# A change to a kernel

A Trainium2 kernel in Tile for eight cores. Each change is traced through the code before it is run; then its result is given, and at the end why.

## The inputs

From the reference program:

~~~python
D_MODEL = 2048
BATCH = 1
SEQ = 256
DEPTH = 2
MLA_HEADS = 8
MLA_Q_LORA = 512
MLA_KV_LORA = 512
MLA_NOPE = 128
MLA_ROPE = 64
MLA_V = 128
MLA_QK = MLA_NOPE + MLA_ROPE
MLSTM_HEADS = 4
MLSTM_DK = 128
MLSTM_DV = 256
MLSTM_CHUNK = 128
CONV_WIDTH = 4
FORGET_BIAS = 3.0
DIL_HEADS = 16
DIL_HEAD_DIM = 128
DIL_PATTERNS = ((128, 1), (512, 4), (2048, 16))
DIL_BLOCK = 128
Q_BLOCK = 128
D_FF = 4 * D_MODEL
ROPE_THETA = 10000.0
NORM_EPS = 1e-6
N_EVEN = (DEPTH + 1) // 2
N_ODD = DEPTH // 2
EVEN_SPLIT_SIZES = (MLA_Q_LORA, MLA_KV_LORA, MLA_ROPE, 2 * MLSTM_HEADS * MLSTM_DK,
                    MLSTM_HEADS * MLSTM_DV, MLSTM_HEADS, MLSTM_HEADS, MLSTM_HEADS * MLSTM_DV)
EVEN_IN = sum(EVEN_SPLIT_SIZES)
EVEN_MIX = MLA_HEADS * MLA_V + MLSTM_HEADS * MLSTM_DV
ODD_MIX = DIL_HEADS * DIL_HEAD_DIM
kernel_name = 'hybrid_mla_mlstm_dilated_trunk'
_drawn_inputs = setup_float32
def setup_float32(seed: int = 0) -> dict:
    key = jax.random.key(0)
    ks = jax.random.split(key, 18)
    f32 = jnp.float32
    res = (2 * DEPTH) ** -0.5
    def dense(k, shape, fan_in, gain=1.0):
        return jax.random.normal(k, shape, f32) * (gain * fan_in ** -0.5)
    def norm_gain(k, shape):
        return 1.0 + 0.05 * jax.random.normal(k, shape, f32)
    return {
        'x': jax.random.normal(ks[0], (BATCH, SEQ, D_MODEL), f32),
        'norm_mix': norm_gain(ks[1], (DEPTH, D_MODEL)),
        'norm_mlp': norm_gain(ks[2], (DEPTH, D_MODEL)),
        'ev_w_in': dense(ks[3], (N_EVEN, D_MODEL, EVEN_IN), D_MODEL),
        'mla_q_norm': norm_gain(ks[4], (N_EVEN, MLA_Q_LORA)),
        'mla_w_uq': dense(ks[5], (N_EVEN, MLA_Q_LORA, MLA_HEADS * MLA_QK), MLA_Q_LORA),
        'mla_kv_norm': norm_gain(ks[6], (N_EVEN, MLA_KV_LORA)),
        'mla_w_ukv': dense(ks[7], (N_EVEN, MLA_KV_LORA, MLA_HEADS * (MLA_NOPE + MLA_V)), MLA_KV_LORA),
        'mlstm_conv_w': dense(ks[8], (N_EVEN, CONV_WIDTH, 2 * MLSTM_HEADS * MLSTM_DK), CONV_WIDTH),
        'mlstm_conv_b': 0.01 * jax.random.normal(ks[9], (N_EVEN, 2 * MLSTM_HEADS * MLSTM_DK), f32),
        'mlstm_b_i': 0.1 * jax.random.normal(ks[10], (N_EVEN, MLSTM_HEADS), f32),
        'mlstm_b_f': FORGET_BIAS + 0.1 * jax.random.normal(ks[11], (N_EVEN, MLSTM_HEADS), f32),
        'ev_w_out': dense(ks[12], (N_EVEN, EVEN_MIX, D_MODEL), EVEN_MIX, res),
        'od_w_qkv': dense(ks[13], (N_ODD, D_MODEL, 3 * ODD_MIX), D_MODEL),
        'od_w_out': dense(ks[14], (N_ODD, ODD_MIX, D_MODEL), ODD_MIX, res),
        'mlp_w1': dense(ks[15], (DEPTH, D_MODEL, D_FF), D_MODEL),
        'mlp_w2': dense(ks[16], (DEPTH, D_FF, D_MODEL), D_FF, res),
        'norm_final': norm_gain(ks[17], (D_MODEL,)),
    }
def setup_float32(seed=0):
    import zlib
    import numpy as np
    out = dict(_drawn_inputs(seed))
    spreads = {}
    factors = {'norm_mix': 4.209,
     'mla_q_norm': 8.0,
     'mla_kv_norm': 8.0,
     'mlstm_conv_b': 200.0,
     'mlstm_b_i': 24.712,
     'mlstm_b_f': 64.0}
    for name, (base, spread) in spreads.items():
        noise = np.random.default_rng([zlib.crc32(name.encode()), seed]).standard_normal(out[name].shape)
        drawn = base * np.exp(spread * noise) if base else spread * noise
        out[name] = __import__('jax').numpy.asarray(drawn.astype(out[name].dtype))
    for name, factor in factors.items():
        out[name] = (out[name] * factor).astype(out[name].dtype)
    return out
def setup_inputs():
    return {k: jnp.asarray(v).astype(jnp.bfloat16) for k, v in setup_float32(0).items()}
~~~

## The kernel

This version passes the check below. Parts that the changes do not touch are left out, as marked.

~~~python
import numpy as np
import concourse.bass as bass
from concourse import mybir
BF = mybir.dt.bfloat16
F32 = mybir.dt.float32
F32R = mybir.dt.float32r
AF = mybir.ActivationFunctionType
OP = mybir.AluOpType
AX = mybir.AxisListType
GROUPS = [list(range(8))]
EPS = 1e-6
NEG = -1e30
def input_shard_spec():
    ax = ("core_a", "core_b", "hbm")
    return {
        "mla_w_uq": (None, None, ax),
        "mla_w_ukv": (None, None, ax),
        "ev_w_out": (None, None, ax),
        "od_w_out": (None, None, ax),
        "mlp_w1": (None, None, ax),
        "mlp_w2": (None, ax, None),
    }
def _tables():
    pos = np.arange(256, dtype=np.float32)
    def cs(d):
        half = d // 2
        inv = 10000.0 ** (-np.arange(half, dtype=np.float32) * 2.0 / d)
        ang = pos[:, None] * inv[None, :].astype(np.float32)
        return np.cos(ang), np.sin(ang)
# ... lines 30 to 43 left out
    def lg(c):
        return np.where(c > 0, np.log(np.maximum(c, 1e-9)) * sc, NEG)
# ... lines 46 to 48 left out
    def __init__(self, srcs):
        self.srcs, self.chunks, self.ids, self.arrival, self.uses = srcs, [], [], None, 2
    def tile(self, k, o, n=128):
        return self.chunks[k // 8][:, (k % 8) * 256 + o:(k % 8) * 256 + o + n]
class Plan:
    def __init__(self, slots):
        self.now, self.cost, self.dma = 11.0, 0.0, 10.0
        self.slots, self.count, self.free = slots, 0, set()
        self.procs, self.events, self.loads, self.emit_load = [], {}, [], None
    def spawn(self, gen, prio):
        self.procs.append([gen, self.now, prio, None])
    def fire(self, name):
        self.events[name] = self.now + self.cost
    def release(self, ids):
        self.free.update(ids)
    def used(self, w):
        w.uses -= 1
        if w.uses == 0:
            self.release(w.ids)
    def pump(self):
        while self.loads:
            w = self.loads[0]
            n = len(w.srcs)
            if any(i >= 0 and i not in self.free for i in range(self.count - self.slots, self.count - self.slots + n)):
                return
            w.ids = list(range(self.count, self.count + n))
            self.count += n
            self.emit_load(w)
            self.dma = max(self.dma, self.now) + 1.6 * n
            w.arrival = self.dma + 2.0
            self.loads.pop(0)
    def _ready(self, p):
        need = p[3]
        if need is None:
            return p[1]
        if isinstance(need, Weights):
            return None if need.arrival is None else max(p[1], need.arrival)
        if all(e in self.events for e in need):
            return max([p[1]] + [self.events[e] for e in need])
        return None
# ... lines 89 to 106 left out
def kernel(tc, ins, outs):
    nc = tc.nc
    SYNC = mybir.DependencyInfo(mybir.DependencyClass.Sync, mybir.DependencyReason.DATA)
# ... lines 110 to 114 left out
    with ExitStack() as es:
# ... lines 116 to 119 left out
        plan = Plan(24)
        recent = []
        def wdma(o, i, cost=1.5):
            ins_ = nc.sync.dma_start(out=o, in_=i)
            acc_ = 0.0
            for prev, c_ in reversed(recent):
                if acc_ >= 2.4:
                    tc.add_manual_dep(ins_.ins, prev.ins.name, SYNC, reason="pace weight loads")
                    break
                acc_ += c_
            recent.append((ins_, cost))
            return ins_
        def chunk():
            return wp.tile([128, 2048], BF, name="wch", tag="wch", bufs=plan.slots)
# ... lines 134 to 137 left out
        pv_ = nc.vector.partition_id()
# ... lines 139 to 141 left out
        def wcols(off, n):
            return win[:, bass.ds(off, n)].rearrange("(k p) n -> p k n", p=128)
        def k16(t):
            return t[:].rearrange("p (k n) -> p k n", k=16)
        def rows(ap):
            return ap.rearrange("o (k p) -> (o k) p", p=128)
        xn = [chunk() for h in range(2)]
        wA_ = [chunk() for _ in range(5)]
        wA = [k16(t) for t in wA_]
        G0 = cst.tile([24, 128], BF, name="G0")
        G = cst.tile([18, 128], BF, name="G")
        wkg = cst.tile([128, 16, 72], BF, name="wkg")
        T = cst.tile([128, 640], F32, name="T")
        wuq = cst.tile([128, 4, 192], BF, name="wuq")
        wukv = cst.tile([128, 4, 256], BF, name="wukv")
        xs = cst.tile([128, 2, 256], BF, name="xs")
        bif = cst.tile([128, 8], BF, name="bif")
# ... lines 159 to 162 left out
        wact = cst.tile([128, 1], F32, name="wact")
        wz = cst.tile([128, 512], BF, name="wz")
        nc.vector.memset(wz[:], 0.0)
        nc.scalar.activation(wact[:], wz[:, 0:1], AF.Exp)
        wdma(wA[0], wcols(pid * 128, 128), 2.9)
        wdma(xn[1][:], x[128:256, :])
        wdma(wkg[:, :, 0:64], win[:, 1024:1088].rearrange("(k p) n -> p k n", p=128), 1.4)
        wdma(wkg[:, :, 64:72], win[:, 3136:3144].rearrange("(k p) n -> p k n", p=128), 0.9)
        nc.scalar.dma_start(out=G[8:12, :], in_=ins["mlstm_conv_w"][0, :, bass.ds(pa_ // 2 * 128, 128)])
        nc.scalar.dma_start(out=G[12:16, :], in_=ins["mlstm_conv_w"][0, :, bass.ds(pa_ // 2 * 128 + 512, 128)])
        nc.scalar.dma_start(out=G[16:17, :], in_=ins["mlstm_conv_b"][0:1, bass.ds(pa_ // 2 * 128, 128)])
        nc.scalar.dma_start(out=G[17:18, :], in_=ins["mlstm_conv_b"][0:1, bass.ds(pa_ // 2 * 128 + 512, 128)])
        wdma(wuq[:], ins["mla_w_uq"][0].rearrange("(k p) n -> p k n", p=128), 1.1)
        wdma(wukv[:], ins["mla_w_ukv"][0].rearrange("(k p) n -> p k n", p=128), 0.8)
        wdma(T[:, 0:128], tab[:, 0:128], 0.2)
        wdma(wA[1], wcols(hd * 128 + 1088, 128), 2.9)
        wdma(wA[2], wcols(hd * 128 + 1600, 128), 2.9)
        wdma(wA[4], wcols(pid * 128 + 2112, 128), 2.9)
        wdma(wA[3], wcols(pid * 128 + 3144, 128), 2.9)
        wdma(xs[:], x[:, c256].rearrange("(h t) n -> t h n", t=128), 0.4)
        wdma(T[:, 128:640], tab[:, 128:640], 0.8)
        hT = [k16(chunk()) for h in range(2)]
        plan.count = 9
        plan.dma = 35.0
        def emit_load(w):
            for src in w.srcs:
                t = chunk()
                for j in range(2):
                    wdma(t[:, j * 1024:(j + 1) * 1024].rearrange("p (k n) -> p k n", k=4),
                         src[j * 512:(j + 1) * 512, :].rearrange("(k p) n -> p k n", p=128), 0.8)
                w.chunks.append(t)
        plan.emit_load = emit_load
        def load_cols(src):
            w = Weights([src[i * 1024:(i + 1) * 1024, :] for i in range(src.shape[0] // 1024)])
            plan.loads.append(w)
            return w
        wo0 = load_cols(ins["ev_w_out"][0])
        w1 = [load_cols(ins["mlp_w1"][0][:, j * 256:(j + 1) * 256]) for j in range(4)]
        w2 = [load_cols(ins["mlp_w2"][0][:, j * 256:(j + 1) * 256]) for j in range(8)]
        wq = [load_cols(ins["od_w_qkv"][0][:, bass.ds(pid * 256 + t * 2048, 256)]) for t in range(3)]
        wo1 = load_cols(ins["od_w_out"][0])
        w1b = [load_cols(ins["mlp_w1"][1][:, j * 256:(j + 1) * 256]) for j in range(4)]
        w2b = [load_cols(ins["mlp_w2"][1][:, j * 256:(j + 1) * 256]) for j in range(8)]
        idf = cst.tile([128, 128], F32, name="idf")
        nc.gpsimd.memset(idf[:], 0.0)
        nc.gpsimd.affine_select(out=idf[:], in_=idf[:], compare_op=OP.not_equal, fill=1.0, base=0,
                                pattern=[[-1, 128]], channel_multiplier=1)
        nc.gpsimd.dma_start(out=G[0:2, :], in_=rows(ins["norm_mlp"][0:1, c256g]))
        nc.gpsimd.dma_start(out=G[2:4, :], in_=rows(ins["norm_mix"][1:2, c256g]))
        nc.gpsimd.dma_start(out=G[4:6, :], in_=rows(ins["norm_mlp"][1:2, c256g]))
        nc.gpsimd.dma_start(out=G[6:8, :], in_=ins["norm_final"][c256g].rearrange("(k p) -> k p", p=128))
        nc.gpsimd.dma_start(out=bif[:, 0:4], in_=ins["mlstm_b_i"][0:1, :].to_broadcast([128, 4]))
        nc.gpsimd.dma_start(out=bif[:, 4:8], in_=ins["mlstm_b_f"][0:1, :].to_broadcast([128, 4]))
        idb = cst.tile([128, 128], BF, name="idb")
        nc.vector.tensor_copy(idb[:], idf[:])
        mhalf = cst.tile([128, 2], F32, name="mhalf")
        nc.vector.memset(mhalf[:], -0.5)
        onesf = cst.tile([128, 1], F32, name="onesf")
        nc.vector.memset(onesf[:], 1.0)
        onesb = cst.tile([128, 1], BF, name="onesb")
        nc.vector.memset(onesb[:], 1.0)
        nones = cst.tile([128, 128], F32, name="nones")
        nc.gpsimd.memset(nones[:], -1.0)
        ntriu = cst.tile([128, 128], F32, name="ntriu")
        nc.gpsimd.affine_select(out=ntriu[:], in_=nones[:], compare_op=OP.is_ge, fill=0.0, base=0,
                                pattern=[[1, 128]], channel_multiplier=-1)
        masks = cst.tile([128, 384], BF, name="masks")
        nc.gpsimd.memset(masks[:, 0:128], 0.0)
        nc.gpsimd.affine_select(out=masks[:, 0:128], in_=masks[:, 0:128], compare_op=OP.is_ge, fill=NEG, base=0,
                                pattern=[[-1, 128]], channel_multiplier=1)
        mcaus, moff, mdiag = masks[:, 0:128], masks[:, 128:256], masks[:, 256:384]
        def mla_tab(h):
            return T[:, h * 64:h * 64 + 32], T[:, h * 64 + 32:h * 64 + 64]
        def dil_tab(h):
            return T[:, 128 + h * 128:192 + h * 128], T[:, 192 + h * 128:256 + h * 128]
        def mm(o, lhsT, rhs, start, stop):
            plan.cost += rhs.shape[-1] * 0.52e-3 + {BF: 0.0, F32R: 0.06}.get(rhs.dtype, rhs.shape[-1] * 0.52e-3 + 0.1)
            return nc.tensor.matmul(o, lhsT=lhsT, rhs=rhs, start=start, stop=stop)
        def transpose(o, i, ident):
            plan.cost += i.shape[0] * 0.6e-3
            return nc.tensor.transpose(o, i, ident)
        def acc(name):
            return pp.tile([128, 512], F32, name=name, tag="acc")
        def tps(name):
            return pp.tile([128, 512], F32, name=name, tag="tps")
        def tpsb(name):
            return pp.tile([128, 1024], BF, name=name, tag="tps")
        def col(name, n=1, dt=F32, bufs=4):
            return act.tile([128, n], dt, name=name, tag=name, bufs=bufs)
        wps = tps("warm")
        for i in range(7):
            mm(wps[:], lhsT=wz[:, 0:128], rhs=wz[:], start=True, stop=True)
        g = cst.tile([128, 42], F32, name="g")
        gps = tpsb("gps")
        nc.tensor.transpose(gps[:, 0:24], G0[:], idb[0:24, 0:24])
        nc.vector.tensor_copy(g[:, 0:24], gps[:, 0:24])
        gq = cst.tile([128, 1], F32, name="gq")
        nc.vector.tensor_copy(gq[:], g[:, bass.ds(pv_ + 16, 1)])
        def late_gains():
            gps = tpsb("gps")
            nc.tensor.transpose(gps[:, 0:18], G[:], idb[0:18, 0:18])
            nc.vector.tensor_copy(g[:, 24:42], gps[:, 0:18])
        biff = cst.tile([128, 2], F32, name="biff")
        def late_bias():
            nc.vector.tensor_copy(biff[:], bif[:].rearrange("p (a h) -> p a h", a=2)[:, :, bass.ds(pv_ // 2, 1)].rearrange("p a o -> p (a o)"))
        def rsqrt_mean(dst, ssq, n):
            nc.vector.tensor_scalar(out=dst, in0=ssq, scalar1=1.0 / n, scalar2=EPS, op0=OP.mult, op1=OP.add)
            nc.gpsimd.tensor_tensor(out=dst, in0=dst, in1=mhalf[:, 0:dst.shape[1]], op=OP.pow)
        def bcast_row(c, name):
            ps = tps("bcps")
            mm(ps[:, 0:128], lhsT=c.to_broadcast([128, 128]), rhs=idf[:], start=True, stop=True)
            r = act.tile([128, 128], F32, name=name, tag=name)
            nc.scalar.copy(r[:], ps[:, 0:128])
            return r
        def bc(ap, shape):
            return ap.unsqueeze(1).to_broadcast(shape)
        def exchange(h, dst, src, gather=True):
            if dst.dtype == BF:
                dst, src = dst.bitcast(F32), src.bitcast(F32)
            with tc.collective(replica_groups=GROUPS, shared_outs=[dst], sems=1, stream=f"h{h}") as cc:
                (s,) = cc.sems
                if gather:
                    cc.remote_dma_broadcast_einops(dst, src, remote_sem=s, repeat="R p f -> S p R f")
                else:
                    cc.remote_dma_broadcast_einops(dst, src, remote_sem=s, rearrange="R p S f -> S p R f")
                cc.wait_inc(s, 16, acquire=[dst])
        def ev_tile(h, n):
            return act.tile([128, 8, n], BF, name=f"ev{h}", tag=f"ev{h}", bufs=2)
        def mine_tile(h, n):
            return act.tile([128, n], BF, name=f"mine{h}", tag=f"mine{h}", bufs=2)
        def stat_into(mine, n, sqs):
            ps = tps("stps")
            for i, sq in enumerate(sqs):
                mm(ps[:, 0:1], lhsT=sq, rhs=onesb[:], start=i == 0, stop=i == len(sqs) - 1)
            nc.vector.tensor_copy(mine[:, n:n + 2].bitcast(F32), ps[:, 0:1])
        def stats_of(ev, n):
            return ev[:, :, n:n + 2].bitcast(F32).rearrange("p r o -> p (r o)")
        r2_, krr, rs0, rsb0, evc, kr_nat, lo_ = {}, {}, {}, {}, {}, {}, {}
        qkraw = cst.tile([128, 2, 3 + 256], F32R, name="qkraw")
        nc.vector.memset(qkraw[:, :, 0:3].bitcast(F32), 0.0)
        dcw = cst.tile([128, 8, 128], F32R, name="dcw")
        wuqr = cst.tile([128, 4, 192], F32R, name="wuqr")
        wukvr = cst.tile([128, 4, 256], F32R, name="wukvr")
        lfs = cst.tile([128, 2], F32, name="lfs")
        lft = cst.tile([128, 2, 2], F32, name="lft")
        gts = cst.tile([128, 2, 2], F32, name="gts")
        kTm = cst.tile([128, 256], BF, name="kTm")
        vm = cst.tile([128, 2, 128], BF, name="vm")
        og, qTm, rhsA = {}, {}, {}
        qkT_, qkrT_ = {}, {}
        va = cst.tile([128, 2, 128], BF, name="va")
        kTd = cst.tile([128, 2, 256], BF, name="kTd")
        vd = cst.tile([128, 2, 256], BF, name="vd")
        minem, xres = {}, {}
        def do_in(h):
            lo = act.tile([128, 16, 128], BF, name="lo", tag=f"mp{h}", bufs=1)
            t = hT[h]
            lo_[h] = lo
            for i in range(2):
                ps = tpsb("xtp")
                for k in range(8):
                    transpose(ps[:, k * 128:(k + 1) * 128], xn[h][:, (8 * i + k) * 128:(8 * i + k + 1) * 128], idb[:])
                tr = act.tile([128, 8, 128], F32, name="tr", tag="tr")
                s_ = slice(8 * i, 8 * i + 8)
                nc.vector.tensor_tensor(out=tr[:], in0=ps[:].rearrange("p (k t) -> p k t", k=8),
                                        in1=g[:, s_].unsqueeze(2).to_broadcast([128, 8, 128]), op=OP.mult)
                nc.scalar.copy(t[:, s_, :], tr[:])
                (nc.gpsimd if i == 0 else nc.vector).tensor_tensor(out=lo[:, s_, :], in0=tr[:], in1=t[:, s_, :], op=OP.subtract)
        def do_c(h):
            ps1 = acc("ps1")
            for i, src in enumerate((hT[h], lo_[h])):
                for k in range(16):
                    mm(ps1[:, 0:128], lhsT=wA[0][:, k], rhs=src[:, k], start=i == 0 and k == 0, stop=i == 1 and k == 15)
            mine = act.tile([128, 130], F32R, name=f"minec{h}", tag=f"minec{h}", bufs=1)
            sq = act.tile([128, 128], F32, name="sqc", tag="dg")
            nc.scalar.activation(sq[:], ps1[:, 0:128], AF.Square)
            nc.vector.tensor_scalar(out=mine[:, 0:128], in0=ps1[:, 0:128], scalar1=gq[:], scalar2=None, op0=OP.mult)
            sps = tps("stps")
            mm(sps[:, 0:1], lhsT=sq[:], rhs=onesf[:], start=True, stop=True)
            nc.vector.tensor_copy(mine[:, 128:130], sps[:, 0:1].to_broadcast([128, 2]))
            ev = act.tile([128, 8, 130], F32R, name=f"evc{h}", tag=f"ev{h}", bufs=2)
            exchange(h, ev[:], mine[:])
            evc[h] = ev
            plan.fire(f"c{h}")
        def do_stat(h):
            ssq = col("ssq")
            sqx = act.tile([128, 2048], BF, name="sqj", tag="tr")
            nc.scalar.activation(sqx[:], xn[h][:], AF.Square, accum_out=ssq[:])
            rs = col("rs0")
            rsqrt_mean(rs[:], ssq[:], 2048.0)
            rs0[h] = rs
            r2 = col("r2")
            nc.vector.tensor_scalar(out=r2[:], in0=rs[:], scalar1=rs[:], scalar2=1.0 / 512.0, op0=OP.mult, op1=OP.mult)
            r2_[h] = r2
        def do_kg(h):
            ps2 = tps("gkr")
            for i, src in enumerate((hT[h], lo_[h])):
                for k in range(16):
                    mm(ps2[:, 0:72], lhsT=src[:, k], rhs=wkg[:, k], start=i == 0 and k == 0, stop=i == 1 and k == 15)
            nc.vector.scalar_tensor_tensor(
                out=gts[:, :, h:h + 1],
                in0=ps2[:, 64:72].rearrange("p (a n) -> p a n", a=2)[:, :, bass.ds(pv_ // 2, 1)],
                scalar=rs0[h][:], in1=biff[:].unsqueeze(2), op0=OP.mult, op1=OP.add)
            kr = act.tile([128, 64], F32, name="kr", tag="kr")
            nc.vector.tensor_scalar(out=kr[:], in0=ps2[:, 0:64], scalar1=rs0[h][:], scalar2=None, op0=OP.mult)
            kr2 = kr[:].rearrange("p (a n) -> p a n", a=2)
            cos, sin = mla_tab(h)
            ka = act.tile([128, 2, 32], F32, name="ka", tag="ra")
            kb = act.tile([128, 2, 32], F32, name="kb", tag="rb")
            ko = act.tile([128, 64], F32, name="ko", tag="ko")
            nc.vector.tensor_tensor(out=ka[:], in0=kr2, in1=bc(cos, [128, 2, 32]), op=OP.mult)
            nc.vector.tensor_tensor(out=kb[:], in0=kr2, in1=bc(sin, [128, 2, 32]), op=OP.mult)
            nc.vector.tensor_tensor(out=ko[:, 0:32], in0=ka[:, 0], in1=kb[:, 1], op=OP.subtract)
            nc.vector.tensor_tensor(out=ko[:, 32:64], in0=ka[:, 1], in1=kb[:, 0], op=OP.add)
            krr[h] = ko
            plan.fire(f"kr{h}")
        def do_gates():
            f = gts[:, 1, :]
            nc.vector.scalar_tensor_tensor(out=lft[:, 0], in0=f, scalar=-1.0, in1=f, op0=OP.mult, op1=OP.min)
            nc.scalar.activation(lft[:, 0], lft[:, 0], AF.Exp)
            nc.scalar.activation(lft[:, 1], lft[:, 0], AF.Ln, bias=1.0)
            nc.scalar.activation(wact[:], wz[:, 0:1], AF.Exp)
            nc.vector.scalar_tensor_tensor(out=lfs[:], in0=f, scalar=0.0, in1=lft[:, 1], op0=OP.min, op1=OP.subtract)
        def do_conv(h, psqk):
            rsb = rsb0[h]
            c0 = 3 + h * 128
            nc.vector.tensor_tensor(out=qkraw[:, :, c0:c0 + 128], in0=psqk[:, 0:256].rearrange("p (a t) -> p a t", a=2),
                                    in1=bc(rsb[:], [128, 2, 128]), op=OP.mult)
            return c0
        def do_conv2(h, c0):
            psc = tps("conv")
            for a in range(2):
                for j in range(4):
                    mm(psc[:, a * 128:(a + 1) * 128], lhsT=dcw[:, 4 * a + j], rhs=qkraw[:, a, c0 - 3 + j:c0 - 3 + j + 128],
                       start=j == 0, stop=j == 3)
            cv = act.tile([128, 2, 128], F32, name="cv", tag="cv")
            for a in range(2):
                nc.vector.tensor_scalar(out=cv[:, a], in0=psc[:, a * 128:(a + 1) * 128], scalar1=g[:, 40 + a:41 + a], scalar2=None, op0=OP.add)
            tq = act.tile([128, 2, 128], F32, name="tq", tag="tq")
            nc.scalar.activation(tq[:], cv[:], AF.Tanh, scale=0.5)
            q_ = act.tile([128, 128], BF, name="qTm", tag="qTm")
            nc.vector.scalar_tensor_tensor(out=q_[:], in0=tq[:, 0], scalar=1.0, in1=cv[:, 0], op0=OP.add, op1=OP.mult)
            nc.vector.scalar_tensor_tensor(out=kTm[:, h * 128:(h + 1) * 128], in0=tq[:, 1], scalar=1.0, in1=cv[:, 1], op0=OP.add, op1=OP.mult)
            qTm[h] = q_
        def do_v(h):
            ps = tps("psv")
            for k in range(16):
                mm(ps[:, 0:128], lhsT=hT[h][:, k], rhs=wA[4][:, k], start=k == 0, stop=k == 15)
            nc.scalar.mul(vm[:, h], ps[:, 0:128], rs0[h][:])
        def do_o(h):
            ps = tps("pso")
            for k in range(16):
                mm(ps[:, 0:128], lhsT=wA[3][:, k], rhs=hT[h][:, k], start=k == 0, stop=k == 15)
            o_ = act.tile([128, 128], F32, name="og", tag="og", bufs=1)
            nc.vector.tensor_tensor(out=o_[:], in0=ps[:, 0:128], in1=rsb0[h][:], op=OP.mult)
            th = act.tile([128, 128], F32, name="oth", tag="oth")
            nc.scalar.activation(th[:], o_[:], AF.Tanh, scale=0.5)
            og[h] = th
        def until(t):
            return max(0.0, t - plan.now - plan.cost), None, None
        def g_start():
            do_in(0)
            yield until(16.0)
            do_c(0)
            do_in(1)
            late_gains()
            late_bias()
            yield until(20.0)
            do_c(1)
            do_stat(0)
            do_stat(1)
            plan.release([0, 1, 2])
            yield until(24.0)
            for h in range(2):
                do_kg(h)
                rsb0[h] = bcast_row(rs0[h][:], "rsb0")
            for j in range(8):
                nc.vector.tensor_scalar(out=dcw[:, j], in0=idf[:], scalar1=g[:, 32 + j:33 + j], scalar2=None, op0=OP.mult)
            nc.scalar.copy(wuqr[:], wuq[:])
            nc.vector.tensor_copy(wukvr[:], wukv[:])
            do_gates()
            plan.fire("gates")
            c0s = []
            psqk = [acc("psqk") for h in range(2)]
            for j, t in ((0, 27.0), (1, 30.0)):
                for h in range(2):
                    yield until(t)
                    for k in range(16):
                        mm(psqk[h][:, j * 128:(j + 1) * 128], lhsT=wA[1 + j][:, k], rhs=hT[h][:, k], start=k == 0, stop=k == 15)
                    if j == 1:
                        c0s.append(do_conv(h, psqk[h]))
            for h in range(2):
                yield until(33.0)
                do_conv2(h, c0s[h])
                plan.fire(f"qk{h}")
                do_v(h)
                plan.fire(f"v{h}")
            for h in range(2):
                yield until(36.0)
                do_o(h)
                plan.fire(f"o{h}")
            plan.release(range(3, 9))
            yield until(38.0)
            for h in range(2):
                ps = tpsb("xrt")
                for j in range(2):
                    transpose(ps[:, j * 128:(j + 1) * 128], xs[:, h, j * 128:(j + 1) * 128], idb[:])
                xt = act.tile([128, 2, 128], F32, name=f"xres{h}", tag=f"xres{h}", bufs=2)
                nc.scalar.copy(xt[:], ps[:, 0:256].rearrange("p (a t) -> p a t", a=2))
                xres[h] = xt
            nc.vector.tensor_copy(masks[:, 128:384], T[:, 384:640])
        def pv_transposes(P, h):
            pt = tpsb("ptps")
            for b in range(h + 1):
                transpose(pt[:, b * 128:(b + 1) * 128], P[:, b * 128:(b + 1) * 128], idb[:])
            PT = act.tile([128, 2, 128], BF, name="PT", tag="PT", bufs=6)
            nc.vector.tensor_copy(PT[:, 0:h + 1], pt[:, 0:128 * (h + 1)].rearrange("p (b t) -> p b t", b=h + 1))
            return PT
        def g_mlstm(h):
            yield 0.5, None, ("gates",)
            lf = lfs[:, h:h + 1]
            yield 3.5, None, None
            nk = 128 * (h + 1)
            ps = tps("aps")
            def rowmat(b):
                o = ps[:, b * 128:(b + 1) * 128]
                mm(o, lhsT=gts[:, 0, b:b + 1].to_broadcast([128, 128]), rhs=idf[:], start=True, stop=False)
                mm(o, lhsT=lfs[:, b:b + 1].to_broadcast([128, 128]), rhs=ntriu[:], start=False, stop=b != h)
                if b == 1:
                    mm(o, lhsT=lfs[:, 0:1].to_broadcast([128, 128]), rhs=nones[:], start=False, stop=False)
                if b == h:
                    mm(o, lhsT=idb[:], rhs=mcaus, start=False, stop=True)
            for b in range(h + 1):
                rowmat(b)
            psb = tps("bps")
            mm(psb[:, 0:1], lhsT=ntriu[:], rhs=lf, start=True, stop=h == 0)
            if h == 1:
                mm(psb[:, 0:1], lhsT=nones[:], rhs=lfs[:, 0:1], start=False, stop=True)
            mx = col("mx")
            nc.vector.tensor_reduce(out=mx[:], in_=ps[:, 0:nk], axis=AX.X, op=OP.max)
            nmx = col("nmx")
            nc.vector.tensor_scalar(out=nmx[:], in0=mx[:], scalar1=0.0, scalar2=-1.0, op0=OP.max, op1=OP.mult)
            p = act.tile([128, 256], F32, name="pm", tag="pm")
            nc.scalar.activation(p[:, 0:nk], ps[:, 0:nk], AF.Exp, bias=nmx[:])
            fl = col("fl")
            nc.vector.tensor_scalar(out=fl[:], in0=psb[:, 0:1], scalar1=nmx[:], scalar2=85.0, op0=OP.add, op1=OP.min)
            nc.scalar.activation(fl[:], fl[:], AF.Exp)
            yield 3.0, None, (f"qk{h}",)
            yield 3.2, None, None
            pss = tps("sps")
            mm(pss[:, 0:nk], lhsT=qTm[h][:], rhs=kTm[:, 0:nk], start=True, stop=True)
            W = act.tile([128, 256], F32, name="Wm", tag="Wm")
            den = col("den")
            nc.vector.scalar_tensor_tensor(out=W[:, 0:nk], in0=pss[:, 0:nk], scalar=0.25 * 128.0 ** -0.5, in1=p[:, 0:nk],
                                           op0=OP.mult, op1=OP.mult, accum_out=den[:])
            nc.vector.scalar_tensor_tensor(out=den[:], in0=den[:], scalar=-1.0, in1=den[:], op0=OP.mult, op1=OP.max)
            nc.vector.tensor_tensor(out=den[:], in0=den[:], in1=fl[:], op=OP.max)
            nc.vector.reciprocal(den[:], den[:])
            Wb = act.tile([128, 256], BF, name="Wb", tag="Wb")
            nc.vector.tensor_scalar(out=Wb[:, 0:nk], in0=W[:, 0:nk], scalar1=den[:], scalar2=0.5, op0=OP.mult, op1=OP.mult)
            yield 1.8, None, (f"v{h}",)
            WT = pv_transposes(Wb, h)
# ... lines 525 to 527 left out
            for b in range(h + 1):
                mm(pso[:, 0:128], lhsT=vm[:, b], rhs=WT[:, b], start=b == 0, stop=b == h)
            nc.vector.scalar_tensor_tensor(out=minem[h][:, 128:256], in0=og[h][:], scalar=1.0, in1=pso[:, 0:128], op0=OP.add, op1=OP.mult)
            plan.fire(f"mlstm{h}")
        def softmax(psS, nk, scale):
            mx = col("smx")
            nc.vector.tensor_reduce(out=mx[:], in_=psS[:, 0:nk], axis=AX.X, op=OP.max)
            nc.vector.tensor_scalar(out=mx[:], in0=mx[:], scalar1=-scale, scalar2=None, op0=OP.mult)
            p = act.tile([128, 256], BF, name="pa", tag="pa", bufs=4)
            den = col("sden")
            nc.scalar.activation(p[:, 0:nk], psS[:, 0:nk], AF.Exp, bias=mx[:], scale=scale, accum_out=den[:])
            nc.vector.reciprocal(den[:], den[:])
            nc.vector.tensor_scalar(out=p[:, 0:nk], in0=p[:, 0:nk], scalar1=den[:], scalar2=None, op0=OP.mult)
            return p
        def g_mla(h):
            yield 0.0, None, (f"c{h}", f"kr{h}")
            yield max(6.0, 29.0 - plan.now), None, None
            ev = evc[h]
            ssq = col("ssqc", 2)
            nc.vector.tensor_reduce(out=ssq[:], in_=ev[:, :, 128:129].bitcast(F32).rearrange("p (a r) o -> p a (r o)", a=2), axis=AX.X, op=OP.add)
            rs = rs0[h]
            rr = col("rr", 2)
            nc.vector.tensor_scalar(out=rr[:], in0=ssq[:], scalar1=r2_[h][:], scalar2=EPS, op0=OP.mult, op1=OP.add)
            nc.gpsimd.tensor_tensor(out=rr[:], in0=rr[:], in1=mhalf[:, 0:2], op=OP.pow)
            nc.vector.tensor_scalar(out=rr[:], in0=rr[:], scalar1=rs[:], scalar2=None, op0=OP.mult)
            ps = acc("psq")
            for k in range(4):
                mm(ps[:, 0:192], lhsT=ev[:, k, 0:128], rhs=wuqr[:, k], start=k == 0, stop=k == 3)
            for k in range(4):
                mm(ps[:, 192:448], lhsT=ev[:, 4 + k, 0:128], rhs=wukvr[:, k], start=k == 0, stop=k == 3)
            qk = act.tile([128, 2, 128], F32, name="qkn", tag="qkn")
            qr = ps[:, 128:192].rearrange("p (a n) -> p a n", a=2)
            cos, sin = mla_tab(h)
            ra = act.tile([128, 2, 32], F32, name="ra", tag="ra")
            rb = act.tile([128, 2, 32], F32, name="rb", tag="rb")
            ro = act.tile([128, 64], F32, name="ro", tag="ro")
            nc.scalar.mul(qk[:, 0], ps[:, 0:128], rr[:, 0:1])
            nc.vector.scalar_tensor_tensor(out=ra[:], in0=qr, scalar=rr[:, 0:1], in1=bc(cos, [128, 2, 32]), op0=OP.mult, op1=OP.mult)
            nc.vector.scalar_tensor_tensor(out=rb[:], in0=qr, scalar=rr[:, 0:1], in1=bc(sin, [128, 2, 32]), op0=OP.mult, op1=OP.mult)
            nc.scalar.mul(qk[:, 1], ps[:, 192:320], rr[:, 1:2])
            nc.vector.tensor_tensor(out=ro[:, 0:32], in0=ra[:, 0], in1=rb[:, 1], op=OP.subtract)
            nc.vector.tensor_tensor(out=ro[:, 32:64], in0=ra[:, 1], in1=rb[:, 0], op=OP.add)
            nc.scalar.mul(va[:, h], ps[:, 320:448], rr[:, 1:2])
            yield 1.5, None, None
            tp = tps("mtp")
            transpose(tp[:, 0:128], qk[:, 0], idf[:])
            transpose(tp[:, 128:256], qk[:, 1], idf[:])
            transpose(tp[0:64, 256:384], krr[h][:], idf[:])
            transpose(tp[0:64, 384:512], ro[:], idf[:])
            qkT = cst.tile([128, 2, 128], F32R, name=f"qkT{h}")
            qkrT = cst.tile([64, 2, 128], F32R, name=f"qkrT{h}")
            nc.scalar.copy(qkT[:], tp[:, 0:256].rearrange("p (a t) -> p a t", a=2))
            nc.vector.tensor_copy(qkrT[:], tp[0:64, 256:512].rearrange("p (a t) -> p a t", a=2))
            qkT_[h], qkrT_[h] = qkT, qkrT
            yield 0.9, None, (() if h == 0 else ("kTa",))
            nk = 128 * (h + 1)
            S = tps("Sa")
            for b in range(h + 1):
                o = S[:, b * 128:(b + 1) * 128]
                mm(o, lhsT=qkT[:, 0], rhs=qkT_[b][:, 1], start=True, stop=False)
                mm(o, lhsT=qkrT[:, 1], rhs=qkrT_[b][:, 0], start=False, stop=b != h)
                if b == h:
                    mm(o, lhsT=idb[:], rhs=mcaus, start=False, stop=True)
            if h == 0:
                plan.fire("kTa")
            p = softmax(S, nk, 192.0 ** -0.5)
            yield 2.0, None, None
            PT = pv_transposes(p, h)
            yield 0.6, None, None
            pso = tps("oa")
            for b in range(h + 1):
                mm(pso[:, 0:128], lhsT=va[:, b], rhs=PT[:, b], start=b == 0, stop=b == h)
            nc.scalar.copy(minem[h][:, 0:128], pso[:, 0:128])
            plan.fire(f"mla{h}")
        EX = 4.2
        def send_x(h, xt, gi):
            mine = mine_tile(h, 258)
            for j in range(2):
                nc.vector.tensor_scalar(out=mine[:, j * 128:(j + 1) * 128], in0=xt[:, j], scalar1=g[:, gi + j:gi + j + 1],
                                        scalar2=None, op0=OP.mult)
            sq = act.tile([128, 2, 128], BF, name="sqx", tag="sqx")
            nc.scalar.activation(sq[:], xt[:], AF.Square)
            return mine, sq
        def send_x2(h, mine, sq):
            stat_into(mine, 256, [sq[:, 0], sq[:, 1]])
            ev = ev_tile(h, 258)
            exchange(h, ev[:], mine[:])
            plan.dma = max(plan.dma, plan.now) + 1.5
            return ev
        def g_out(h, ev, ws, kmap, gi):
            yield EX, h, ws
            ps = acc("pso")
            for m in range(2):
                for i in range(16):
                    k, src = kmap(i, ev)
                    mm(ps[:, m * 128:(m + 1) * 128], lhsT=ws.tile(k, m * 128), rhs=src, start=i == 0, stop=i == 15)
            plan.used(ws)
            xt = act.tile([128, 2, 128], F32, name=f"xres{h}", tag=f"xres{h}", bufs=2)
            nc.vector.tensor_tensor(out=xt[:], in0=ps[:, 0:256].rearrange("p (a t) -> p a t", a=2), in1=xres[h][:], op=OP.add)
            xres[h] = xt
            mine, sq = send_x(h, xt, gi)
            yield 1.0, None, None
            return send_x2(h, mine, sq)
        def g_mlp(h, ev, wa, wb):
            yield EX, 10 + h, wa[0]
            ssq = col("ssqx")
            nc.vector.tensor_reduce(out=ssq[:], in_=stats_of(ev, 256), axis=AX.X, op=OP.add)
            rs = col("rs2")
            nc.vector.tensor_scalar(out=rs[:], in0=ssq[:], scalar1=1.0 / 2048.0, scalar2=EPS, op0=OP.mult, op1=OP.add)
            nc.vector.reciprocal(rs[:], rs[:])
            ht = act.tile([128, 8, 128], BF, name=f"hid{h}", tag=f"hid{h}", bufs=1)
            for b in range(2):
                ps = acc("hps")
                for m in range(4):
                    mc = b * 4 + m
                    yield 0.0, None, wa[mc // 2]
                    for k in range(16):
                        mm(ps[:, m * 128:(m + 1) * 128], lhsT=wa[mc // 2].tile(k, mc % 2 * 128),
# ... lines 646 to 648 left out
                r = act.tile([128, 512], F32, name="relu", tag="relu", bufs=3)
# ... lines 650 to 654 left out
            mp = act.tile([128, 8, 256], BF, name=f"mp{h}", tag=f"mp{h}", bufs=1)
            for b in range(4):
                ps = acc("pps")
                for m in range(4):
# ... lines 659 to 661 left out
                    for k in range(8):
                        mm(ps[:, m * 128:(m + 1) * 128], lhsT=wb[mc // 2].tile(k, mc % 2 * 128), rhs=ht[:, k], start=k == 0, stop=k == 7)
# ... lines 664 to 677 left out
            xt = act.tile([128, 2, 128], F32, name=f"xres{h}", tag=f"xres{h}", bufs=2)
# ... lines 679 to 683 left out
        def g_dil(h, ev):
# ... lines 685 to 691 left out
            for j, dst in enumerate((ps[:, 0:256], ps[:, 256:512], psv[:, 0:256])):
                if j:
                    yield 0.0, None, wq[j]
                for k in range(16):
                    mm(dst, lhsT=ev[:, k // 2, (k % 2) * 128:(k % 2) * 128 + 128], rhs=wq[j].tile(k, 0, 256), start=k == 0, stop=k == 15)
                plan.used(wq[j])
                if j == 1:
                    cos, sin = dil_tab(h)
                    da = act.tile([128, 4, 2, 64], F32, name="da", tag="relu", bufs=3)
                    db = act.tile([128, 4, 2, 64], F32, name="db", tag="relu", bufs=3)
                    qkr = act.tile([128, 4, 128], BF, name="qkr", tag="qkn")
# ... lines 703 to 714 left out
            qT = act.tile([128, 2, 128], BF, name="qTd", tag="qTa")
# ... lines 716 to 720 left out
            P = []
            for a in range(2):
                S = tps("Sd")
# ... lines 724 to 728 left out
            PT = []
# ... lines 730 to 742 left out
        def g_final(h, xt):
            xg = act.tile([128, 2, 128], BF, name="xg", tag="qTa")
            for j in range(2):
                nc.vector.tensor_scalar(out=xg[:, j], in0=xt[:, j], scalar1=g[:, 30 + j:31 + j], scalar2=None, op0=OP.mult)
            sq = act.tile([128, 2, 128], BF, name="sqx", tag="sqx")
# ... lines 748 to 760 left out
            o = act.tile([128, 8, 256], BF, name="o", tag=f"mp{h}", bufs=1)
            nc.vector.tensor_scalar(out=o[:], in0=ev[:, :, 0:256], scalar1=rs[:], scalar2=None, op0=OP.mult)
            nc.sync.dma_start(out=out[0, h * 128:(h + 1) * 128, :], in_=o[:].rearrange("p r n -> p (r n)"))
        def kmap0(i, ev):
            return (i, ev[:, i, 0:128]) if i < 8 else (i, ev[:, i - 8, 128:256])
        def kmap1(i, ev):
            return i, ev[:, i // 2, (i % 2) * 128:(i % 2) * 128 + 128]
# ... lines 768 to 791 left out
~~~

## The check

Each version is built for the chip and then run in the instruction-level simulator with its race detector on. The run must end, and the outputs must be finite and agree with the reference within bounds. A version can fail by a data race, a semaphore race, a deadlock, NaN or inf, wrong values, a read of memory that it has not written, or a refusal by the build. The simulator fills memory that was never written with NaN and refuses most reads of bytes that still belong to an earlier tile. Tile gives a tile its slot at its first write; tiles of one tag take their slots in the order in which the code first writes them, while other ready work may be reordered; a deadlock over slots is found when the kernel is built. The race detector takes semaphore waits and drains, with what follows from them, as order. Queue order serves between TensorE's matmuls and transposes, except in the row-tile case below; on another engine it does not order a compute instruction's write after an earlier compute instruction's read, whatever the distance. It also counts as data races, when nothing orders them, two engines on one PSUM bank and 32-partition quadrant, reads included; two matmuls from different row tiles of one tiling mode into one bank and quadrant; and two Pool instructions in which different Q7 cores both read or both write the same 16 partitions, the cores being counted from each operand's start partition. A wait on an engine's compute instruction covers its earlier compute instructions. Most reads of SBUF or PSUM bytes last written under another tensor's name are refused, padding included.

## Change 1, to the kernel above

~~~diff
--- before.py
+++ after.py
@@ -257,7 +257,6 @@
         nc.tensor.transpose(gps[:, 0:24], G0[:], idb[0:24, 0:24])
         nc.vector.tensor_copy(g[:, 0:24], gps[:, 0:24])
         gq = cst.tile([128, 1], F32, name="gq")
-        nc.vector.tensor_copy(gq[:], g[:, bass.ds(pv_ + 16, 1)])
         def late_gains():
             gps = tpsb("gps")
             nc.tensor.transpose(gps[:, 0:18], G[:], idb[0:18, 0:18])
@@ -314,25 +313,36 @@
         kTd = cst.tile([128, 2, 256], BF, name="kTd")
         vd = cst.tile([128, 2, 256], BF, name="vd")
         minem, xres = {}, {}
-        def do_in(h):
-            lo = act.tile([128, 16, 128], BF, name="lo", tag=f"mp{h}", bufs=1)
-            t = hT[h]
-            lo_[h] = lo
-            for i in range(2):
-                ps = tpsb("xtp")
-                for k in range(8):
-                    transpose(ps[:, k * 128:(k + 1) * 128], xn[h][:, (8 * i + k) * 128:(8 * i + k + 1) * 128], idb[:])
-                tr = act.tile([128, 8, 128], F32, name="tr", tag="tr")
-                s_ = slice(8 * i, 8 * i + 8)
-                nc.vector.tensor_tensor(out=tr[:], in0=ps[:].rearrange("p (k t) -> p k t", k=8),
-                                        in1=g[:, s_].unsqueeze(2).to_broadcast([128, 8, 128]), op=OP.mult)
-                nc.scalar.copy(t[:, s_, :], tr[:])
-                (nc.gpsimd if i == 0 else nc.vector).tensor_tensor(out=lo[:, s_, :], in0=tr[:], in1=t[:, s_, :], op=OP.subtract)
-        def do_c(h):
-            ps1 = acc("ps1")
-            for i, src in enumerate((hT[h], lo_[h])):
-                for k in range(16):
-                    mm(ps1[:, 0:128], lhsT=wA[0][:, k], rhs=src[:, k], start=i == 0 and k == 0, stop=i == 1 and k == 15)
+        xps, trs = {}, {}
+        def idle_pe(n):
+            for i in range(n):
+                mm(wps[:], lhsT=wz[:, 0:128], rhs=wz[:], start=True, stop=True)
+        def do_tr(h, i):
+            ps = tpsb("xtp")
+            for k in range(8):
+                transpose(ps[:, k * 128:(k + 1) * 128], xn[h][:, (8 * i + k) * 128:(8 * i + k + 1) * 128], idb[:])
+            xps[h, i] = ps
+        def do_hi(h, i):
+            tr = act.tile([128, 8, 128], F32, name="tr", tag="tr")
+            s_ = slice(8 * i, 8 * i + 8)
+            nc.vector.tensor_tensor(out=tr[:], in0=xps[h, i][:].rearrange("p (k t) -> p k t", k=8),
+                                    in1=g[:, s_].unsqueeze(2).to_broadcast([128, 8, 128]), op=OP.mult)
+            nc.scalar.copy(hT[h][:, s_, :], tr[:])
+            trs[h, i] = tr
+        def do_lo(h, i, eng):
+            if i == 0:
+                lo_[h] = act.tile([128, 16, 128], BF, name="lo", tag=f"mp{h}", bufs=1)
+            s_ = slice(8 * i, 8 * i + 8)
+            eng.tensor_tensor(out=lo_[h][:, s_, :], in0=trs[h, i][:], in1=hT[h][:, s_, :], op=OP.subtract)
+        cps = {}
+        def do_c(h, i):
+            if i == 0:
+                cps[h] = acc("ps1")
+            src = (hT[h], lo_[h])[i]
+            for k in range(16):
+                mm(cps[h][:, 0:128], lhsT=wA[0][:, k], rhs=src[:, k], start=i == 0 and k == 0, stop=i == 1 and k == 15)
+        def do_cpost(h):
+            ps1 = cps[h]
             mine = act.tile([128, 130], F32R, name=f"minec{h}", tag=f"minec{h}", bufs=1)
             sq = act.tile([128, 128], F32, name="sqc", tag="dg")
             nc.scalar.activation(sq[:], ps1[:, 0:128], AF.Square)
@@ -344,12 +354,14 @@
             exchange(h, ev[:], mine[:])
             evc[h] = ev
             plan.fire(f"c{h}")
-        def do_stat(h):
-            ssq = col("ssq")
-            sqx = act.tile([128, 2048], BF, name="sqj", tag="tr")
-            nc.scalar.activation(sqx[:], xn[h][:], AF.Square, accum_out=ssq[:])
+        xssq = {}
+        def do_sq(h):
+            xssq[h] = col("ssq")
+            sqx = act.tile([128, 2048], BF, name="sqj", tag=f"ev{h}", bufs=2)
+            nc.scalar.activation(sqx[:], xn[h][:], AF.Square, accum_out=xssq[h][:])
+        def do_rs(h):
             rs = col("rs0")
-            rsqrt_mean(rs[:], ssq[:], 2048.0)
+            rsqrt_mean(rs[:], xssq[h][:], 2048.0)
             rs0[h] = rs
             r2 = col("r2")
             nc.vector.tensor_scalar(out=r2[:], in0=rs[:], scalar1=rs[:], scalar2=1.0 / 512.0, op0=OP.mult, op1=OP.mult)
@@ -370,10 +382,10 @@
             ka = act.tile([128, 2, 32], F32, name="ka", tag="ra")
             kb = act.tile([128, 2, 32], F32, name="kb", tag="rb")
             ko = act.tile([128, 64], F32, name="ko", tag="ko")
-            nc.vector.tensor_tensor(out=ka[:], in0=kr2, in1=bc(cos, [128, 2, 32]), op=OP.mult)
-            nc.vector.tensor_tensor(out=kb[:], in0=kr2, in1=bc(sin, [128, 2, 32]), op=OP.mult)
-            nc.vector.tensor_tensor(out=ko[:, 0:32], in0=ka[:, 0], in1=kb[:, 1], op=OP.subtract)
-            nc.vector.tensor_tensor(out=ko[:, 32:64], in0=ka[:, 1], in1=kb[:, 0], op=OP.add)
+            nc.gpsimd.tensor_tensor(out=ka[:], in0=kr2, in1=bc(cos, [128, 2, 32]), op=OP.mult)
+            nc.gpsimd.tensor_tensor(out=kb[:], in0=kr2, in1=bc(sin, [128, 2, 32]), op=OP.mult)
+            nc.gpsimd.tensor_tensor(out=ko[:, 0:32], in0=ka[:, 0], in1=kb[:, 1], op=OP.subtract)
+            nc.gpsimd.tensor_tensor(out=ko[:, 32:64], in0=ka[:, 1], in1=kb[:, 0], op=OP.add)
             krr[h] = ko
             plan.fire(f"kr{h}")
         def do_gates():
@@ -421,30 +433,49 @@
         def until(t):
             return max(0.0, t - plan.now - plan.cost), None, None
         def g_start():
-            do_in(0)
-            yield until(16.0)
-            do_c(0)
-            do_in(1)
+            do_tr(0, 0)
+            do_tr(0, 1)
+            idle_pe(4)
+            do_hi(0, 0)
+            do_hi(0, 1)
+            do_lo(0, 0, nc.gpsimd)
+            do_lo(0, 1, nc.vector)
+            do_sq(0)
+            do_c(0, 0)
+            idle_pe(1)
+            do_tr(1, 0)
+            do_tr(1, 1)
+            do_c(0, 1)
+            nc.vector.tensor_copy(gq[:], g[:, bass.ds(pv_ + 16, 1)])
+            do_hi(1, 0)
+            do_cpost(0)
+            do_lo(1, 0, nc.gpsimd)
+            do_hi(1, 1)
+            do_sq(1)
+            do_rs(0)
             late_gains()
             late_bias()
-            yield until(20.0)
-            do_c(1)
-            do_stat(0)
-            do_stat(1)
+            do_kg(0)
+            do_lo(1, 1, nc.vector)
+            rsb0[0] = bcast_row(rs0[0][:], "rsb0")
+            idle_pe(4)
+            do_c(1, 0)
+            do_c(1, 1)
+            do_cpost(1)
+            tc.keep_in_program_order(nc.gpsimd.tensor_copy(wuqr[:], wuq[:]))
+            tc.keep_in_program_order(nc.gpsimd.tensor_copy(wukvr[:], wukv[:]))
+            do_rs(1)
+            do_kg(1)
+            rsb0[1] = bcast_row(rs0[1][:], "rsb0")
+            do_gates()
+            plan.now = 26.0
+            plan.fire("gates")
+            for j in range(8):
+                tc.keep_in_program_order(nc.gpsimd.tensor_scalar(out=dcw[:, j], in0=idf[:], scalar1=g[:, 32 + j:33 + j], scalar2=None, op0=OP.mult))
             plan.release([0, 1, 2])
-            yield until(24.0)
-            for h in range(2):
-                do_kg(h)
-                rsb0[h] = bcast_row(rs0[h][:], "rsb0")
-            for j in range(8):
-                nc.vector.tensor_scalar(out=dcw[:, j], in0=idf[:], scalar1=g[:, 32 + j:33 + j], scalar2=None, op0=OP.mult)
-            nc.scalar.copy(wuqr[:], wuq[:])
-            nc.vector.tensor_copy(wukvr[:], wukv[:])
-            do_gates()
-            plan.fire("gates")
+            psqk = [acc("psqk") for h in range(2)]
             c0s = []
-            psqk = [acc("psqk") for h in range(2)]
-            for j, t in ((0, 27.0), (1, 30.0)):
+            for j, t in ((0, 26.0), (1, 30.5)):
                 for h in range(2):
                     yield until(t)
                     for k in range(16):
@@ -452,13 +483,15 @@
                     if j == 1:
                         c0s.append(do_conv(h, psqk[h]))
             for h in range(2):
-                yield until(33.0)
+                yield until(32.8)
                 do_conv2(h, c0s[h])
                 plan.fire(f"qk{h}")
+            for h in range(2):
+                yield until(33.5)
                 do_v(h)
                 plan.fire(f"v{h}")
             for h in range(2):
-                yield until(36.0)
+                yield until(36.5)
                 do_o(h)
                 plan.fire(f"o{h}")
             plan.release(range(3, 9))
@@ -541,7 +574,7 @@
             return p
         def g_mla(h):
             yield 0.0, None, (f"c{h}", f"kr{h}")
-            yield max(6.0, 29.0 - plan.now), None, None
+            yield (24.5 if h == 0 else 30.0) - plan.now, None, None
             ev = evc[h]
             ssq = col("ssqc", 2)
             nc.vector.tensor_reduce(out=ssq[:], in_=ev[:, :, 128:129].bitcast(F32).rearrange("p (a r) o -> p a (r o)", a=2), axis=AX.X, op=OP.add)
~~~

### Trace

1. Hunks in order.
 - The `gq` copy leaves the setup block.
 - `do_in` splits into `do_tr` (PSUM tag `tps`), `do_hi` (tag `tr`, `hT`) and `do_lo` (tag `mp{h}`). `do_c` splits into `do_c(h, i)` (tag `acc`) and `do_cpost`. `idle_pe` writes `wps` again.
 - `do_stat` splits into `do_sq` and `do_rs`; `sqj` moves from tag `tr` to `ev{h}`.
 - The rotary work on `kr` moves from Vector to Pool.
 - `g_start` is reordered up to the gates with no yield; `wuqr`, `wukvr` and `dcw` move to Pool; `plan.now = 26.0` is set.
 - The order of conv and v changes, and so do the `g_mla` delays.

2. `gq`. It is declared where it was, and written by `nc.vector.tensor_copy(gq[:], g[:, bass.ds(pv_ + 16, 1)])` after `do_c(0, 1)`. Its first reader is `scalar1=gq[:]` in `do_cpost(0)`, two calls later, and the next is in `do_cpost(1)`. The source column lies in 16..23, which the copy to `g[:, 0:24]` filled. `late_gains` writes columns 24..41 afterwards. Written before read, under its own name.

3. `wps` reuse. The seven warm-up matmuls write it, then `idle_pe(4)`, `idle_pe(1)` and `idle_pe(4)` do. Could its slot already belong to an `xtp` tile? A tile is released only after all its accessors, so the slot stays with `wps` through the last idle matmul. Each matmul has start=True and a full 512-column fp32 output, which is exactly one bank. TensorE writes land in issue order (the Trainium skill's PSUM page), and nothing reads the bank.

4. Does holding that slot starve tag `tps`? The buffer count is on an unseen line. The first writes run: `gps`, xtp(0,0), xtp(0,1), xtp(1,0), xtp(1,1), `stps`, `gps`, `gkr`, `bcps`, and so on. xtp(0,0) is freed by `do_hi(0, 0)`, which needs only its own transposes and `g`. xtp(1,0) is freed by `do_hi(1, 0)`, before `do_cpost(0)` asks for `stps`; `do_hi(1, 1)` frees the next. Even two slots beside `wps` make progress: with (1,0) and (1,1) live, `stps` waits for `do_hi(1, 0)`, which needs nothing from `stps`. The idle matmuls need only `wz` and `wps`. No cycle.

5. Tag `tr`. The order is tr(0,0), tr(0,1), tr(1,0), tr(1,1). With two slots, tr(1,0) and tr(1,1) take the slots that `do_lo(0, 0, nc.gpsimd)` and `do_lo(0, 1, nc.vector)` free, in whichever order these finish; both come earlier in code. With one slot, tr(0,1) waits for the Pool subtract of (0,0), whose inputs are tr(0,0) and `hT[0]` columns 0..7, both from `do_hi(0, 0)`. tr(1,1) likewise waits for `do_lo(1, 0)`, emitted ahead of it. Either count clears.

6. `do_c`. `do_c(0, 0)` reads all 16 blocks of `hT[0]`, written by `do_hi(0, 0)` and `do_hi(0, 1)`. `do_c(0, 1)` reads `lo_[0]`, halves from Pool and Vector, both emitted before. For h=1, `do_hi(1, 1)` and `do_lo(1, 1)` both precede `do_c(1, 0)`. Flags: the first matmul has i=0, k=0, start=True; a middle one (i=0, k=15) has neither; the last (i=1, k=15) stops. The transposes between the halves go to other tiles and hence other banks, so their bit clearing does not touch this group. `cps[h]` is set at i=0 and read at i=1 and in `do_cpost(h)`. The sum is unchanged.

7. `sqj` under `ev{h}`. Sizes: `sqj` 2048*2 = 4096 bytes, `evc` 8*130*4 = 4160, later `ev` 8*258*2 = 4128; the maximum stays 4160. With two slots, `sqj` takes the first and `evc` the second while `sqj` is released after its only access. The next `ev_tile(h)` takes the `sqj` slot. Can a peer's broadcast arrive while this core still writes `sqj`? The destination is declared in `shared_outs`, and the collective's ready signals hold its peers; the local square is an accessor whose release the new tile needs. Nobody reads `sqj`, and `evc` is filled by all eight ranks before `acquire=[dst]`. Closed by the ready signal and the release together.

8. Statistics and `do_kg`. `do_sq(0)` fills `xssq[0]`, `do_rs(0)` makes `rs0[0]` and `r2_[0]`, and `late_bias` fills `biff`; all precede `do_kg(0)`. For h=1, `do_sq(1)` and `do_rs(1)` precede `do_kg(1)`. The `ssq`, `rs0` and `r2` columns have four buffers for two uses. `do_gates` follows both halves of `gts`.

9. Rotary on Pool. The inputs `kr`, `T`, `ka` and `kb` are SBUF, never PSUM: the Vector multiply from `ps2` into `kr` remains. The Trainium skill says consecutive Pool instructions are no barrier between Q7 cores. Here every operand starts at partition 0 and covers 128, so each core meets only its own 16 partitions, and Tile adds the waits from `ka`, `kb` to `ko`. The two `ko` writes are disjoint columns.

10. `wuqr`, `wukvr` and `dcw` on Pool. Sources `wuq`, `wukv`, `idf` and `g` are SBUF; the outputs remain F32R, converted by the writer as before. `dcw` index j runs 0, 4, 7, reading g columns 32, 36, 39, filled by `late_gains`. The readers, `do_conv2` and `g_mla`, come later in code. What `keep_in_program_order` does internally is not printed. Could holding these on Pool make a cycle? They need early DMAs and the gains; earlier Pool work (subtracts, pow, rotary) needs nothing from them. An `evc` wait before them needs only peers' sends, which precede the copies on every core.

11. Plan. `plan.release([0, 1, 2])` follows `do_sq(1)`, `do_c(1, 1)` and every transpose of `xn`, so the two x chunks and `wA[0]` have had their last reads emitted. Nine chunks plus fifteen loads fill 24 slots as before. `until(26.0)` gives 0. In `g_mla`, `24.5 - plan.now` may be negative; `run` is not printed, but `_ready` still demands that events exist, and `c0`, `kr0`, `wuqr` and `dcw` are all emitted before the first yield. So an odd time changes only emission order.

12. Tags later on. The `psqk` pair and `psq` of `g_mla(0)` share tag `acc`, whose buffer count is unseen; the second `psqk` matmuls need only `wA[2]` and `hT`, nothing that `psq` writes. Both `do_conv2` before `do_v`: `qk{h}` and `v{h}` fire only after their own writers, and `g_mlstm` waits for each.

13. Weighing. No new read precedes its writer, no operand breaks an engine rule, and no slot cycle closes. The riskiest new access is `sqj` sharing slots with a remotely written `evc`, closed by release plus the collective's `shared_outs`; next is `wps`, closed by release after the last idle matmul. The remaining doubt lies in unseen buffer counts and the Pool ordering call. The forecast is a pass.

Verdict before the run: it passes the check (chance of passing: 77 in 100).

### Result

The version passed the check.

## Why change 1 passed

A near version read memory that it had not written, or went out of bounds:

~~~text
concourse.bass_interp.WorkerFailure: Worker process crashed during simulation: 2 (exit code 1), 3 (exit code 1)
Worker 2 raised RuntimeError: Attempt to read data for sbuf tensor biff_198 (id: 35) accessed memory that's uninitialized
(The other workers' errors are in this exception's `raised`, and on stderr.)
~~~

From that version to this one:

~~~diff
--- before.py
+++ after.py
@@ -454,8 +454,8 @@
             do_sq(1)
             do_rs(0)
+            late_gains()
+            late_bias()
             do_kg(0)
             do_lo(1, 1, nc.vector)
-            late_gains()
-            late_bias()
             rsb0[0] = bcast_row(rs0[0][:], "rsb0")
             idle_pe(4)
~~~

The weak place is `biff`. `do_kg` reads it as `in1=biff[:].unsqueeze(2)` when it forms the gate pre-activations, and its only writer is the copy inside `late_bias()`. Tile derives a dependency from the order in which the code traces the accesses, so a read traced before any write has no writer to wait for.

In this version `late_gains()` and `late_bias()` stand between `do_rs(0)` and `do_kg(0)`; `late_bias()` is the line that keeps the order, because the read then waits for the copy out of `bif`.

In the near version both calls came after `do_kg(0)` and `do_lo(1, 1, nc.vector)`. The message names the tensor, `biff_198`, and says its memory was uninitialized, which fits `do_kg(0)` reading before the copy; it does not name the instruction, but `do_kg` is the only printed reader. The old kernel was safe because `late_bias()` preceded its first `do_kg`.

`late_gains()` moved too, yet its columns 24 to 41 of `g` are first needed by `dcw`, further down in both versions, so that half is not what failed. The rule comes from the code and the message.

On a chip. No chip run of this version is shown, and a pass in the simulator leaves that open.

The trace in hindsight. The forecast was right. Step 8 decided it: "`late_bias` fills `biff`; all precede `do_kg(0)`" is exactly the order that the near version broke.

Step 10 is wrong to speak of "An `evc` wait before them". By default `cc.wait_inc` executes nothing and holds no engine; this core's later accesses of the buffer in `acquire=[dst]` wait for the count. Those are the reads of `ev` in `g_mla`, traced after the Pool copies, so no such wait stands before the copies. The conclusion that no cycle closes there is unaffected.

Steps 4, 5 and 12 argued over unprinted buffer counts, step 10 over `keep_in_program_order`, and step 11 over the unprinted `run`; the pass settles these for this build and simulator only. Step 7 leaned on ready signals whose emission is not printed.

To carry over. When a change moves helper calls that fill a constant tile, check that each tile's writer is traced before the first instruction that reads it, since Tile makes a read wait only for writes traced earlier.
